# A change to a kernel

A Trainium2 kernel in raw Bass. Each change is traced through the code before it is run; then its result is given, and at the end why.

## The inputs

From the reference program:

~~~python
D_MODEL = 1024
BATCH = 1
SEQ = 512
DEPTH = 1
D_CONV = D_MODEL // 2
CONV_WIDTH = 31
M_INNER = D_MODEL // 2
M_HEADS = 4
M_HEAD_DIM = M_INNER // M_HEADS
QK_CONV_WIDTH = 4
CHUNK = 64
N_GROUPS = 4
E_PER_GROUP = 8
N_EXPERTS = N_GROUPS * E_PER_GROUP
TOP_K = 2
D_EXPERT = D_MODEL // 2
EXPERT_ROWS = 128
RMS_EPS = 1e-6
LN_EPS = 1e-5
IN_WIDTHS = (D_CONV, D_CONV, M_INNER, M_INNER, M_INNER, M_INNER, M_HEADS, M_HEADS, D_MODEL, D_MODEL)
D_IN = 2 * D_CONV + 4 * M_INNER + 2 * M_HEADS + 2 * D_MODEL
DEPTH_2 = 2
N_A_LAYERS = DEPTH_2 // 2
N_B_LAYERS = DEPTH_2 - N_A_LAYERS
A_HEADS = 8
A_DK = 128
A_DV = 128
A_CONV = 4
A_CHUNK = 64
A_QK = A_HEADS * A_DK
A_V = A_HEADS * A_DV
A_IN = 2 * A_QK + 2 * A_V + 2 * A_HEADS
B_HEADS = 16
B_KV_HEADS = 4
B_GROUP = B_HEADS // B_KV_HEADS
B_DH = 64
B_WINDOW = 128
B_BLOCK = 128
FFN_DIM = 2816
FFN_CONV = 3
EPS = 1e-6
_drawn_inputs = setup_inputs
def setup_inputs(seed=0):
    out = dict(first_inputs(seed))
    for name, value in second_inputs(seed + 1).items():
        if name != "x":
            out[name + "_2"] = value
    return out
def setup_inputs(seed=0):
    import zlib
    import numpy as np
    out = dict(_drawn_inputs(seed))
    spreads = {}
    factors = {'g_norm1': 6.671,
     'conv_dw_b': 5.256,
     'conv_ln_g': 8.0,
     'conv_ln_b': 6.669,
     'qk_conv_b': 7.338,
     'm_norm_g': 8.0,
     'g_norm2': 3.239,
     'b_rg': 8.0,
     'b_re': 8.0,
     'kv_norm_2': 3.631,
     'kv_b_2': 3.668,
     'b_norm_2': 6.147,
     'b_b_q_2': 8.0,
     'b_b_o_2': 9.834,
     'f_conv_b_2': 2.992,
     'b_sinks_2': 7.7}
    for name, (base, spread) in spreads.items():
        noise = np.random.default_rng([zlib.crc32(name.encode()), seed]).standard_normal(out[name].shape)
        drawn = base * np.exp(spread * noise) if base else spread * noise
        out[name] = __import__('jax').numpy.asarray(drawn.astype(out[name].dtype))
    for name, factor in factors.items():
        out[name] = (out[name] * factor).astype(out[name].dtype)
    return out
~~~

## The kernel

This version passes the check below. Parts that the changes do not touch are left out, as marked.

~~~python
from contextlib import ExitStack
import numpy as np
import concourse.bass as bass
from concourse import mybir
ALU = mybir.AluOpType
ACT = mybir.ActivationFunctionType
AX = mybir.AxisListType.X
F32 = mybir.dt.float32
F32R = mybir.dt.float32r
I32 = mybir.dt.int32
P = 128
D = 1024
T = 512
KD = D // P
NT = T // P
# ... lines 16 to 24 left out
HALF, QUARTER = 64, 32
# ... lines 26 to 40 left out
VECS = [("c", 8), ("b_ada", 48), ("g_norm1", 8), ("conv_dw_w", TAPS * 4), ("conv_dw_b", 4), ("conv_ln_g", 4),
        ("conv_ln_b", 4), ("qk_conv_w", 32), ("qk_conv_b", 8), ("m_norm_g", 4), ("g_norm2", 8), ("g_final", 8),
        ("a_norm", 8), ("a_conv_w", 96), ("a_onorm", 1), ("kv_norm", 8), ("kv_b", 2), ("b_norm", 8), ("b_b_q", 8),
# ... lines 44 to 61 left out
UNITS2 = ([f"a_in{i}" for i in range(8)] + ["a_out0", "a_out1"] + [f"up0_{i}" for i in range(FU)]
          + [f"down0_{i}" for i in range(6)] + ["kv", "w_q0", "w_q1", "w_o0", "w_o1"]
          + [f"up1_{i}" for i in range(FU)] + [f"down1_{i}" for i in range(6)])
UNITS = UNITS1 + UNITS2
NU1, NU = len(UNITS1), len(UNITS)
# ... lines 67 to 73 stand in the diff
G_CONV, G_MOUT, G_WOUT, G_AIN, G_AOUT, G_UP0, G_DN0, G_KV, G_WQ, G_WO, G_UP1, G_DN1 = 10, 12, 14, 16, 24, 26, 37, 39, 40, 42, 44, 55
TILE_DONE, UNIT_USED, EMPTIED = [], {}, []
_mm, _ev = 0, {"A": 0, "D": 0, "X": 0}
for _us, _e in GROUPS:
    if _us[0] == "conv_out" and _ev["A"] == 40:
        _ev["A"] += 1
    if _us[0] == "a_out0":
        _ev["X"] += 2 * KD
    for _u in _us[:-1]:
        _mm += 4
        UNIT_USED[_u] = _mm
    TILE_DONE.append([_mm + j + 1 for j in range(4)])
    _mm += 4
    UNIT_USED[_us[-1]] = _mm
    _ev[_e] += 4
    EMPTIED.append((_e, _ev[_e]))
PIECES_IN, PIECES_MIX = 40, 24
PIECES1 = PIECES_IN + PIECES_MIX
MIX_SETS = 2
def tile_done(u, j):
    if UNITS[u] == "kv" and j == 2:
        j = 3
    return UNIT_USED[UNITS[NU1 - 1]] + 4 * (u - NU1) + j + 1
GROUPED = (2, 3, 4, 5, 6)
def sq_count(n):
    return sum(KD + 1 if i in GROUPED else KD for i in range(n))
# ... lines 100 to 106 stand in the diff
    slots = nc.dram_tensor("slot_table", [SLOT_COLS * P, 2], I32, kind="Internal").ap()
    ctx = ExitStack()
    with ctx:
# ... lines 110 to 112 left out
        def S(name):
            if name not in sems:
                sems[name] = ctx.enter_context(nc.semaphore(name))
            return sems[name]
        PS = ctx.enter_context(nc.psum_tensor("PS", [P, 8, 512], F32))
        with ExitStack() as views:
            def view(name, *dims):
                return views.enter_context(nc.sbuf_tensor(name, [P, *dims], F32R))
            h_r = view("h_r", KD, T)
# ... lines 122 to 127 left out
            x_r = view("x_r", KD, T)
        h = sb("h", [P, KD, T])
        ring = sb("ring", [P, 2, 8, 512])
        A = sb("A", [P, 59, 512])
        x = sb("x", [P, KD, T])
        sq = sb("sq", [P, 2, T])
        rstd = sb("rstd", [P, T])
# ... lines 135 to 141 left out
        def V(name, i=0, n=1):
            return vec[:, VOFF[name] + i:VOFF[name] + i + n]
# ... lines 144 to 150 left out
        wif = sb("wif", [P, KD, 64])
# ... lines 152 to 157 left out
        wg = wif
# ... lines 159 to 209 left out
        k_tok = [ring[:, 1, 2 * c:2 * c + 2, :].rearrange("p a (b c) -> p (a b) c", c=P) for c in range(NT)]
# ... lines 211 to 221 left out
        o_tok = by_head(56)
        o_sum, o_std = [sb(f"o_{n}", [P, NT, DH]) for n in ("sum", "std")]
# ... lines 224 to 229 stand in the diff
        x_main, x_rest = A[:, 44:46, :], A[:, 46, 0:KD * QUARTER]
        hid_main, hid_rest, up_rest = A[:, 47, :], A[0:HALF, 48, 0:256], A[0:HALF, 48, 256:512]
        hT_main, hT_rest = A[:, 49, :], A[:, 50, 0:2 * HALF]
        yb = [A[:, 51:53, :], A[0:QUARTER, 53:55, :]]
# ... lines 234 to 250 left out
        def freed(eng, g):
            if g >= 0:
                e, n = EMPTIED[g]
                eng.wait_ge(S({"A": "ev_act", "D": "ev_dve", "X": "xt"}[e]), n)
# ... lines 255 to 296 left out
        def unit_here(eng, name):
            u = UIDX[name]
            eng.wait_ge(S(f"unit{u % 2}"), 16 * (u // 2 + 1))
        @block.sync
        def _(sp):
# ... lines 302 to 310 left out
            def load_first(u):
                sp.dma_start(ring[:, u], wall[u]).then_inc(S(f"unit{u}"), 16)
# ... lines 313 to 316 left out
            sp.dma_start(wif[:], w_if).then_inc(S("small2"), 16)
# ... lines 318 to 327 left out
            for u in range(2, NU1):
# ... lines 329 to 331 left out
                sp.wait_ge(S("mm"), UNIT_USED[UNITS[u - 2]])
                sp.dma_start(ring[:, u % 2], wall[u]).then_inc(S(f"unit{u % 2}"), 16)
            sp.wait_ge(S("mm"), UNIT_USED["in9"])
            sp.dma_start(x[:], xt_in).then_inc(S("x_in"), 16)
            def gate_of(q, j, e):
                sp.dma_start(moe_gate[q][j], e[:, 0].rearrange("a p k n -> p (a k) n")).then_inc(S(f"wg{q}{j}"), 16)
# ... lines 338 to 341 left out
            sp.wait_ge(S("mm"), TILE_DONE[G_MOUT + 1][3])
# ... lines 343 to 347 left out
            sp.wait_ge(S("mm"), UNIT_USED["w_out0"])
            gate_of(1, 0, wexp[2:3])
            sp.wait_ge(S("mm"), UNIT_USED["w_out1"])
# ... lines 351 to 395 left out
            for u in range(NU1, NU1 + 2):
                sp.dma_start(ring[:, u % 2], wall[u]).then_inc(S(f"unit{u % 2}"), 16)
            for j in range(2):
                rwait(sp, S(f"sc{j}"), 32 * n + 16 * NT)
            rwait(sp, S("m_pc"), 2 * PRODUCTS * n)
# ... lines 401 to 408 stand in the diff
                load(u0 + 1)
                with sp.Fori(0, (FU - 3) // 2) as i:
                    for j in range(2):
                        sp.wait_ge(S("mm"), 8 * i + UNIT_USED[UNITS[u0 + j]])
                        sp.dma_start(ring[:, (u0 + j) % 2], wall[bass.ds(2 * i + u0 + 2 + j, 1)].rearrange("a p k n -> p (a k) n")).then_inc(S(f"unit{(u0 + j) % 2}"), 16)
                load(u0 + FU - 1)
            for u in range(NU1 + 2, UIDX["up0_0"]):
                if u == UIDX["a_out1"]:
# ... lines 417 to 419 left out
            for u in range(UIDX["down0_0"], UIDX["w_q1"] + 1):
# ... lines 421 to 423 left out
            for u in range(UIDX["w_q1"] + 1, UIDX["up1_0"]):
                load(u)
            load_up(1)
            for u in range(UIDX["down1_0"], NU):
# ... lines 428 to 432 left out
        def _(pe):
# ... lines 434 to 445 left out
            def norm(n, bank):
                for k in range(KD):
                    pe.wait_ge(S("sq"), sq_count(n) + k + 1)
                    mm(PS[:, bank, :], ones, sq[:, k % 2, :], start=k == 0, stop=k == KD - 1).then_inc(S("sq_used"), 1)
# ... lines 450 to 455 left out
            def norm_total(n):
                pe.wait_ge(S("sq"), sq_count(n + 1))
                mm(PS[:, NORM_BANK[n], :], ones, sq[:, 0, :], start=True, stop=True).then_inc(S("sq_used"), 1)
# ... lines 459 to 492 left out
            def v_rows():
                pe.wait_ge(S("ev_act"), 36)
# ... lines 495 to 498 left out
            def conv_mean():
                pe.wait_ge(S("ev_act"), 38)
# ... lines 501 to 514 left out
            for g in range(10):
# ... lines 516 to 518 left out
                for j in range(4):
# ... lines 520 to 522 left out
                    pe.wait_ge(S("w_lo"), p + 1)
# ... lines 524 to 544 left out
            def head_scores(hd):
                pe.wait_ge(S("ev_act"), 39)
# ... lines 547 to 556 left out
            pe.wait_ge(S("ev_act"), 41)
# ... lines 558 to 578 left out
            def out_tile_of(q, u_hi, u_lo):
                slot, ks, cols = out_piece(q)
                pe.wait_ge(S("w_lo"), PIECES_IN + q + 1)
                w_lo = ring_r[:, slot, ks, cols]
# ... lines 583 to 680 left out
            with pe.Fori(0, n) as d:
                for q in range(2):
                    for j in range(2):
                        pe.wait_ge(S(f"wg{q}{j}"), 16 * d + 16)
# ... lines 685 to 732 left out
            def sgroup(g, rhs, frees=False, sums=None, emptied=None):
                name = GROUPS[g][0][0]
                freed(pe, g - 2)
                for j in range(4):
                    pe.wait_ge(S("w_lo"), split_count(UIDX[name], j))
# ... lines 738 to 746 left out
                    if sums is not None:
                        pe.wait_ge(S("ev_dve"), EMPTIED[g - 1][1] - 4 + j + 1)
                        pe.wait_ge(S("l_sq"), sums + j + 1)
                        mm(PS[:, 4 * ((g + 1) % 2) + j, :], ones, sq[:, (sums + j) % 2, :], start=True, stop=True).then_inc(S("l_mm"), 1)
            def first_tile(g, split, n):
                name = GROUPS[g][0][0]
                freed(pe, g - 2)
                pe.wait_ge(S("w_lo"), split_count(UIDX[name], 0))
# ... lines 755 to 762 left out
            def other_tiles(g, tiles):
                name = GROUPS[g][0][0]
                for j in tiles:
                    pe.wait_ge(S("w_lo"), split_count(UIDX[name], j))
# ... lines 767 to 769 left out
            def a_tile(m):
                pe.wait_ge(S("w_lo"), split_count(NU1 + m // 4, m % 4))
                for k in range(KD):
                    if m == 0:
                        pe.wait_ge(S("h_lo"), KD * (1 + MIX_SETS) + k + 1)
                    last = product(PS[:, m, :], w_split(unit_slot(UNITS[NU1 + m // 4]), k, slice((m % 4) * P, (m % 4 + 1) * P)), h_split(k), k == 0, k == KD - 1)
# ... lines 776 to 792 left out
                last = nc.tensor.transpose(PS[:, 7, 16 * t:16 * t + 16], ab_rows[:, t * P:(t + 1) * P], ident[0:2 * DH, 0:2 * DH])
            last.then_inc(S("ab_mm"), 1)
            pe.wait_ge(S("std"), 4)
# ... lines 796 to 805 stand in the diff
            last.then_inc(S("gc_mm"), 1)
            for t in range(NT):
                for which in range(2):
# ... lines 809 to 822 left out
            def heads(bank, lhs, rhs, sets=(0, 1)):
                for hd in range(4 * sets[0], 4 * sets[-1] + 4):
                    last = mm(PS[:, bank + hd // 4, (hd % 4) * P:(hd % 4 + 1) * P], lhs(hd), rhs(hd), start=True, stop=True)
                return last
            def row_sums(c):
                heads(6 * (c % 2), lambda hd: dl[1][:, c, hd:hd + 1].broadcast_to([P, P]), lambda hd: C("tri_incl")).then_inc(S("d_gc"), 1)
# ... lines 829 to 832 left out
            for c in range(NT):
# ... lines 834 to 837 left out
                if c:
                    pe.wait_ge(S("d_ua"), 2 * c)
                heads(4, lambda hd: A[:, 8 + hd, cols], lambda hd: A[:, hd, cols]).then_inc(S("d_kk"), 1)
# ... lines 841 to 847 stand in the diff
                    for lo in (0, 64):
                        last = mm(PS[lo:lo + 64, c, hd * 32:hd * 32 + 32], inv[c][lo:lo + 32, hd, lo:lo + 64], inv_t[lo:lo + 32, DH * c + hd, 0:32], start=True, stop=True)
                last.then_inc(S("d_lm"), 1)
# ... lines 851 to 918 left out
            def ffn(layer, g_up, g_dn, split, n):
# ... lines 920 to 922 left out
                pe.wait_ge(S("std"), n + 1)
                sgroup(g_up + 1, h_split)
                with pe.Fori(0, (FU - 3) // 2) as i:
                    for j in range(2):
                        pe.wait_ge(S("ev_dve"), 8 * i + EMPTIED[g_up + j][1])
                        for t in range(4):
                            pe.wait_ge(S("w_lo"), 8 * i + split_count(u0 + 2 + j, t))
# ... lines 930 to 933 left out
                for m in range(2):
                    g = g_dn + m
                    freed(pe, g - 2)
                    for ui in range(3):
                        u = UIDX[f"down{layer}_{3 * m + ui}"]
                        nk = 8 if ui < 2 else FT - 16
                        for j in range(4):
                            pe.wait_ge(S("w_lo"), split_count(u, j))
# ... lines 942 to 952 left out
            pe.wait_ge(S("w_lo"), split_count(UIDX["kv"], 3))
# ... lines 954 to 959 left out
            pe.wait_ge(S("std"), 6)
# ... lines 961 to 1023 left out
        def _(act):
            a_ = nc.scalar.activation
            LN_EXP, SIGMOID, SILU = 6, 2, 18
            chain = [0]
            def table(number):
                nc.scalar.add_instruction(mybir.InstLoadActFuncSet(name=nc.get_next_instruction_name(), engine=mybir.EngineType.Activation, act_func_set_id=number))
            def link(ins):
                chain[0] += 1
                ins.then_inc(S("act"), 1)
                act.wait_ge(S("act"), chain[0])
            def inv_sqrt(dst, src, e, scale):
                link(a_(dst, src, ACT.Ln, bias=eps[:, e:e + 1], scale=scale))
                return a_(dst, dst, ACT.Exp, scale=-0.5)
            def norm(n, between=()):
                for k in range(KD):
# ... lines 1039 to 1042 left out
                    if k >= 2 and n not in GROUPED:
                        act.wait_ge(S("sq_used"), used_count(n) + k - 1)
                    a_(A[:, k, :] if n in GROUPED else sq[:, k % 2, :], x[:, k, :], ACT.Square).then_inc(S("sq"), 1)
                if n in GROUPED:
                    act.wait_ge(S("sq_used"), used_count(n) + 1)
                    a_(sq[:, 0, :], PS[:, NORM_BANK[n], :], ACT.Copy).then_inc(S("sq"), 1)
# ... lines 1049 to 1055 stand in the diff
            a_(silc[:], V("c", 0, KD), ACT.Silu).then_inc(S("eps"), 1)
            table(LN_EXP)
            norm(0)
            def ada_rows_out(a):
                act.wait_ge(S("ada_row"), a + 1)
                a_(ada_sums(a), PS[:, ada_bank(a), :], ACT.Copy).then_inc(S("ada_ev"), 1)
            def w_hi_in(p):
                if p < PIECES_IN:
                    g, j = p // 4, p % 4
                    act.wait_ge(S(f"unit{g % 2}"), 16 * (g // 2 + 1))
                    if p >= 2:
                        act.wait_ge(S("mm"), p - 1)
                    a_(in_hi(p), ring[:, g % 2, :, j * P:(j + 1) * P], ACT.Copy).then_inc(S("w_hi"), 1)
            for a in range(4):
                ada_rows_out(a)
            for k in range(KD):
                act.wait_ge(S("h"), k + 1)
                a_(x_r[:, k, :], h[:, k, :], ACT.Copy).then_inc(S("h_hi"), 1)
# ... lines 1074 to 1083 left out
            for g in range(10):
                for j in range(4):
                    p = 4 * g + j
                    w_hi_in(p + 2)
                    act.wait_ge(S("mm"), TILE_DONE[g][j])
                    if p == 24:
                        act.wait_ge(S("ada_used"), 6)
                    a_(A[:, 4 * g + j, :], PS[:, 4 * (g % 2) + j, :], ACT.Copy if g in (0, 2, 3, 4) else ACT.Sigmoid).then_inc(S("ev_act"), 1)
                    if g == 0 and j == 0:
                        ada_rows_out(5)
                    if p == 36:
                        act.wait_ge(S("gT_mm"), 1)
                        a_(A[:, 16:20, :], PS[:, 0:4, :], ACT.Copy).then_inc(S("ev_act"), 1)
                    if p == 37:
                        for n, m in enumerate(HEAD_ORDER):
                            act.wait_ge(S("qk_cv"), n + 1)
                            a_(A[:, 44 + m, :], A[:, 44 + m, :], ACT.Silu).then_inc(S("qk"), 1)
# ... lines 1101 to 1108 left out
            inv_sqrt(rstd[:], PS[:, 3, :], 1, 1.0 / DC).then_inc(S("cl_ev"), 1)
            def out_w_hi(q):
                slot, ks, cols = out_piece(q)
                act.wait_ge(S(f"unit{slot}"), 16 * (UIDX["conv_out"] // 2 + 1))
                if q >= 4:
                    act.wait_ge(S("mm"), out_tile(q - 4))
                a_(out_hi(q), ring[:, slot, ks, cols], ACT.Copy).then_inc(S("w_hi"), 1)
            def last_w_hi(p):
                slot = unit_slot(f"w_out{p // 4}")
                act.wait_ge(S(f"unit{slot}"), 16 * (UIDX["w_out0"] // 2 + 1))
                if p >= 2:
                    act.wait_ge(S("mm"), TILE_DONE[G_WOUT + (p - 2) // 4][(p - 2) % 4])
                a_(in_hi(p), ring[:, slot, :, (p % 4) * P:(p % 4 + 1) * P], ACT.Copy).then_inc(S("w_hi"), 1)
            act.wait_ge(S("gT_ev"), 1)
            for hd in range(MH):
# ... lines 1124 to 1126 left out
                for s in range(NT):
# ... lines 1128 to 1130 left out
                    if s < NT - 1:
                        a_(A[:, 52 + s, (s + 1) * P:T], A[:, 0, (s + 1) * P:T], ACT.Exp, bias=bias).then_inc(S("ml_w"), 1)
                if hd == 0:
                    for i in range(CT):
                        act.wait_ge(S("cl_n"), i + 1)
                        a_(A[:, 40 + i, :], A[:, 40 + i, :], ACT.Silu, bias=V("conv_ln_b", i)).then_inc(S("ya_in"), 1)
# ... lines 1137 to 1141 left out
                for i in HEAD_INPUTS[hd]:
                    act.wait_ge(S("ya_in"), i + 1)
                    a_(h_r[:, i, :], A[:, 40 + i, :], ACT.Copy).then_inc(S("h_hi"), 1)
# ... lines 1145 to 1158 left out
            for hd in range(MH):
                out_w_hi(8 + hd)
                act.wait_ge(S("hm"), hd + 1)
                a_(hid_r[:, 16 + hd, :], A[:, 8 + hd, :], ACT.Copy).then_inc(S("h_hi"), 1)
            for q in range(12, 16):
                out_w_hi(q)
            for k in range(KD):
# ... lines 1166 to 1168 left out
                a_(merged_hi(k), A[:, 24 + k, :], ACT.Copy).then_inc(S("h_hi"), 1)
# ... lines 1170 to 1175 left out
            a_(lgT, PS[:, 4, :], ACT.Copy).then_inc(S("rexp"), 1)
            act.wait_ge(S("logits"), 5)
            inv_sqrt(rstdT[:], PS[:, 7, 64:64 + NT], 0, 1.0 / (QUARTER * D)).then_inc(S("std"), 1)
            act.wait_ge(S("std"), 2)
# ... lines 1180 to 1200 left out
            with act.Fori(0, n) as d:
                for q in range(2):
                    done, turned = 2 * PRODUCTS * d, 8 * d
                    act.wait_ge(S("m_pc"), done + m_done(q, 0))
                    a_(hid_main, PS[:, 3, :], ACT.Silu).then_inc(S("m_sg"), 1)
                    act.wait_ge(S("m_pc"), done + m_done(q, 1))
                    a_(hid_rest, PS[HALF:P, 5, 0:256], ACT.Copy).then_inc(S("m_sg"), 1)
                    act.wait_ge(S("m_h"), 8 * d + (4 * q + 1))
                    a_(hid_rest, hid_rest, ACT.Silu).then_inc(S("m_sg"), 1)
                    act.wait_ge(S("m_pc"), done + m_done(q, 3))
                    a_(up_rest, PS[HALF:P, 5, 0:256], ACT.Copy).then_inc(S("m_sg"), 1)
                    act.wait_ge(S("m_tr"), turned + (4 * q + 3))
                    a_(hT_main, PS[:, 3, :], ACT.Copy).then_inc(S("m_ht"), 1)
# ... lines 1214 to 1216 left out
                    a_(yb[0], PS[:, 6:8, :], ACT.Copy).then_inc(S("m_y0"), 1)
# ... lines 1218 to 1222 left out
            def w_hi(u, j, load_count=None, free_count=None, slot=None):
                slot = u % 2 if slot is None else slot
                act.wait_ge(S(f"unit{slot}"), 16 * (u // 2 + 1) if load_count is None else load_count)
                if free_count is not None or u > NU1:
                    act.wait_ge(S("mm"), tile_done(u - 1, j) if free_count is None else free_count)
                a_(w_hi_r[:, :, j * P:(j + 1) * P], ring[:, slot, :, j * P:(j + 1) * P], ACT.Copy).then_inc(S("w_hi"), 1)
            def h_hi(ready, count, src=None, dst=None):
                for k in range(KD):
                    act.wait_ge(S(ready), count - KD + k + 1)
                    a_((h_hi_r if dst is None else dst)[:, k, :], h[:, k, :] if src is None else A[:, src + k, :], ACT.Copy).then_inc(S("h_hi"), 1)
            def x_hi(n, gain_name, first=0, dst=h_hi_r, free=None):
                for k in range(KD):
# ... lines 1235 to 1237 left out
                    a_(dst[:, k, :], x[:, k, :], ACT.Identity, scale=V(gain_name, first + k)).then_inc(S("h_hi"), 1)
# ... lines 1239 to 1247 left out
            def sum_out(i):
# ... lines 1249 to 1251 left out
                a_(l_sum[i], PS[:, 4 * ((i // 4 + 1) % 2) + i % 4, :], ACT.Copy).then_inc(S("l_ev"), 1)
            for m in range(24):
                if m == 4:
# ... lines 1255 to 1265 left out
                    table(SILU)
                for p in ([9] if m == 0 else [8 + m // 2 + 1] if m in (2, 4, 6) else [m + 5] if 8 <= m < 23 else []):
                    w_hi(NU1 + p // 4, p % 4)
# ... lines 1269 to 1274 left out
                act.wait_ge(S("ev_dve"), EMPTIED[G_AIN][1] - 4 + m + 1)
                u = A[:, m if m < 16 else 30 + m, :]
                a_(u, u, ACT.Silu).then_inc(S("a_silu"), 1)
                if m >= 9:
                    sum_out(m - 9)
                if m == 17:
                    table(LN_EXP)
                    for i in range(8):
                        act.wait_ge(S("l_ev"), i + 1)
                        a_(l_sum[i], l_sum[i], ACT.Ln, bias=eps[:, 0:1]).then_inc(S("l_ln"), 1)
                    for i in range(8):
                        act.wait_ge(S("l_ln"), i + 1)
# ... lines 1287 to 1300 stand in the diff
                            act.wait_ge(S("l_ev"), i + 1)
                            a_(l_sum[i], l_sum[i], ACT.Ln, bias=eps[:, 0:1]).then_inc(S("l_ln"), 1)
                        for i in range(8, 16):
                            act.wait_ge(S("l_ln"), i + 1)
                            a_(l_sum[i], l_sum[i], ACT.Exp, scale=-0.5).then_inc(S("l_r"), 1)
                        table(SILU)
            table(LN_EXP)
            def heads_of(bank):
                return PS[:, bank:bank + 2, :].rearrange("p a (b c) -> p (a b) c", c=P)
            act.wait_ge(S("gc"), 1)
            a_(dl[4][:], dl[2][:], ACT.Exp).then_inc(S("eg"), 1)
            for t in range(NT):
                b = 4 * (t % 2)
                act.wait_ge(S("vk_mm"), 2 * t + 1)
                a_(v_tok[t], heads_of(b), ACT.Copy).then_inc(S("vt"), 1)
                act.wait_ge(S("vk_mm"), 2 * t + 2)
                a_(k_tok[t], heads_of(b + 2), ACT.Copy).then_inc(S("kt"), 1)
# ... lines 1318 to 1323 left out
            for c in range(NT):
                if c + 1 < NT:
                    row_factor(c + 1)
                act.wait_ge(S("d_arg"), c + 1)
                a_(attn[c], attn[c], ACT.Exp).then_inc(S("d_D"), 1)
                act.wait_ge(S("d_ua"), 2 * c + 1)
# ... lines 1330 to 1335 stand in the diff
            for c in range(NT):
                act.wait_ge(S("d_lm"), c + 1)
                for lo in (32, 96):
                    last = a_(q5[lo:lo + 32, c, :], PS[lo:lo + 32, c, 0:256], ACT.Copy)
                last.then_inc(S("d_la"), 1)
            for c in range(NT):
                act.wait_ge(S("d_lm"), NT + c + 1)
                for lo in (0, 64):
                    a_(inv[c][lo:lo + 32, :, lo + 32:lo + 64], PS[lo:lo + 32, 4 + c, 0:256].rearrange("p (a b) -> p a b", b=32), ACT.Copy, scale=-1.0).then_inc(S("d_la"), 1)
# ... lines 1345 to 1350 stand in the diff
                for hd in range(4 * s, 4 * s + 4):
                    last = a_((rstd if s else sub_t)[:, (hd % 4) * P:(hd % 4 + 1) * P], PS[:, 2 * (c % 2) + s, (hd % 4) * P:(hd % 4 + 1) * P], ACT.Square, accum_out=o_sum[:, c, hd:hd + 1])
                if s:
# ... lines 1354 to 1357 left out
            def o_hi(c):
                cols = slice(c * P, (c + 1) * P)
                act.wait_ge(S("o"), 2 * c + 2)
                a_(hid_r[:, 0:DH, cols], h[:, :, cols], ACT.Copy).then_inc(S("h_hi"), 2)
            for c in range(NT):
                for s in range(2):
# ... lines 1364 to 1366 left out
                    a_(sq[:, s, :], PS[:, 4 + s, :], ACT.Copy).then_inc(S("d_vs"), 1)
                if c:
                    o_factor(c - 1)
                w_hi(u, c)
# ... lines 1371 to 1384 left out
            def ffn(layer, g_up):
                ev0 = EMPTIED[g_up][1] - 4
                u0 = UIDX[f"up{layer}_0"]
                def unit(u, par, i):
# ... lines 1389 to 1392 left out
                    for j in range(2):
                        act.wait_ge(S("ev_dve"), 4 * u + ev0 + j + 1)
                        t = A[:, 22 + 4 * par + j, :]
                        a_(t, t, ACT.Silu).then_inc(S("f_act"), 1)
                        next_hi(2 + j)
                def hidden(tiles):
                    for t in tiles:
                        act.wait_ge(S("f_hid"), FT * layer + t + 1)
                        a_(hidden_hi(t), A[:, t, :], ACT.Copy).then_inc(S("f_hi"), 1)
# ... lines 1402 to 1408 left out
                act.wait_ge(S("mm"), UNIT_USED[f"up{layer}_{FU - 1}"])
# ... lines 1410 to 1429 left out
            def features_out(u):
                b, g = u // KVH, u % KVH
                act.wait_ge(S("at_ot"), u + 1)
                a_(h[:, 2 * g:2 * g + 2, b * P:(b + 1) * P], PS[:, 6 + u % 2, 256:512].rearrange("p (a b) -> p a b", b=P), ACT.Copy).then_inc(S("at_o"), 1)
            def block_hi(b):
                cols = slice(b * P, (b + 1) * P)
                act.wait_ge(S("at_o"), KVH * (b + 1))
                a_(h_hi_r[:, :, cols], h[:, :, cols], ACT.Copy).then_inc(S("h_hi"), 2)
# ... lines 1438 to 1440 left out
            for u in range(ATT):
# ... lines 1442 to 1449 left out
                a_(dst, src, ACT.Copy).then_inc(S("at_pt"), 1)
# ... lines 1451 to 1467 left out
        def _(dve):
            chain = [0]
            ts, tt, stt, cp = nc.vector.tensor_scalar, nc.vector.tensor_tensor, nc.vector.scalar_tensor_tensor, nc.vector.tensor_copy
            def link(ins):
                chain[0] += 1
                ins.then_inc(S("dve"), 1)
                dve.wait_ge(S("dve"), chain[0])
# ... lines 1475 to 1480 left out
            def w_lo_in(upto):
                while pieces[0] < upto:
# ... lines 1483 to 1485 left out
                    dve.wait_ge(S("w_hi"), p + 1)
                    tt(ring_r[:, p // 4 % 2, :, cols], ring[:, p // 4 % 2, :, cols], in_hi(p).bitcast(F32), ALU.subtract).then_inc(S("w_lo"), 1)
# ... lines 1488 to 1505 left out
            def mod_ev(first, n, bank):
                cols = slice(4 * first, 4 * (first + n))
                dve.wait_ge(S("ada_sum"), first + n)
                tt(mod[:, cols], PS[:, bank, cols], V("b_ada", 4 * first, 4 * n), ALU.add).then_inc(S("mod_ev"), 1)
# ... lines 1510 to 1512 left out
            def norm(n, g, dst, done):
                dve.wait_ge(S("std"), n + 1)
                for k in range(KD):
                    stt(dst[:, k, :], x[:, k, :], g[:, k:k + 1], rstd[:], ALU.mult, ALU.mult).then_inc(S(done), 1)
            dve.wait_ge(S("std"), 1)
            for k in range(KD):
                tt(h[:, k, :], x[:, k, :], rstd[:], ALU.mult).then_inc(S("h_pre"), 1)
# ... lines 1520 to 1600 left out
            def out_w_lo(q):
                slot, ks, cols = out_piece(q)
                dve.wait_ge(S("w_hi"), PIECES_IN + q + 1)
                tt(ring_r[:, slot, ks, cols], ring[:, slot, ks, cols], out_hi(q).bitcast(F32), ALU.subtract).then_inc(S("w_lo"), 1)
            def last_w_lo(p):
                slot, cols = unit_slot(f"w_out{p // 4}"), slice((p % 4) * P, (p % 4 + 1) * P)
# ... lines 1607 to 1636 left out
                dve.wait_ge(S("mm"), out_tile(q))
# ... lines 1638 to 1714 left out
            dve.wait_ge(S("std"), 2)
# ... lines 1716 to 1771 left out
            for f in range(FIXED):
                dve.wait_ge(S("rank"), 2 + f)
                tt(idx[:, f, 0, :], PS[:, 5 + 2 * f, 0:2], C("nobody"), ALU.add).then_inc(S("posi"), 1)
                tt(idx[0:QUARTER, f, 1, :], PS[0:QUARTER, 4 + 2 * f, 0:2], C("nobody")[0:QUARTER], ALU.add).then_inc(S("posi"), 1)
# ... lines 1776 to 1823 left out
            def w_lo(u, j, count=None, slot=None):
                slot = u % 2 if slot is None else slot
                dve.wait_ge(S("w_hi"), split_count(u, j) if count is None else count)
                cols = slice(j * P, (j + 1) * P)
                tt(ring_r[:, slot, :, cols], ring[:, slot, :, cols], w_hi_r[:, :, cols].bitcast(F32), ALU.subtract).then_inc(S("w_lo"), 1)
# ... lines 1829 to 1833 left out
            for t in range(NT):
# ... lines 1835 to 1838 left out
                stt(yy, y2[:, 0:D], wtok[:, 0, t:t + 1], yy, ALU.mult, ALU.add).then_inc(S("y_sum"), 1)
# ... lines 1840 to 1857 left out
            def x_lo(split, ks, gain_name, first=0, dst=h_r, top=h_hi_r, free=None):
                for k in ks:
# ... lines 1860 to 1862 left out
                    stt(dst[:, k, :], x[:, k, :], V(gain_name, first + k), top[:, k, :].bitcast(F32), ALU.mult, ALU.subtract).then_inc(S("h_lo"), 1)
            def last_residual(g, split, gain_name, first, next_unit, bias_of=None, free=None):
# ... lines 1865 to 1868 left out
                w_lo(next_unit, 3)
                h_sets[0] += 1
            h_sets[0] += 1
            w_lo(NU1 + 1, 0)
            dve.wait_ge(S("ab_mm"), 1)
            cp(ab_rows, PS[0:2 * DH, 4, :]).then_inc(S("ab_ev"), 1)
            w_lo(NU1 + 1, 1)
            norm(2, V("g_final", 0, KD), x, "xt")
            w_lo(NU1 + 1, 2)
# ... lines 1878 to 1884 stand in the diff
                if m == 1:
                    dve.wait_ge(S("ab_mm"), 2)
                    pab = PS[:, 7, 0:64].rearrange("p (a b) -> p a b", b=16)
                    link(cp(ab[:, :, 0:DH], pab[:, :, 0:DH]))
                    tt(ab[:, :, DH:2 * DH], pab[:, :, DH:2 * DH], R("a_gate")[:, 0:DH].rearrange("p (a b) -> p a b", a=1).broadcast_to([P, NT, DH]),
                       ALU.add).then_inc(S("ab_ev"), 1)
                if m == 8:
# ... lines 1892 to 1897 left out
                    stt(dl[1][:], dl[1][:], -1.0, glast[:].rearrange("p (a b) -> p a b", a=1).broadcast_to([P, NT, DH]), ALU.mult, ALU.mult).then_inc(S("g"), 1)
                for p in ([9 + m // 2] if m in (1, 3, 5, 7) else [m + 4] if m > 8 else []):
                    w_lo(NU1 + p // 4, p % 4)
                dve.wait_ge(S("mm"), TILE_DONE[g][m % 4])
                dst = A[:, m if m < 16 else 30 + m, :]
                z = A[:, 16 + m % 2, :]
                link(tt(z, PS[:, 4 * (g % 2) + m % 4, :], token_scale, ALU.mult))
                conv(dst, z, 4, lambda j: V("a_conv_w", 24 * j + m), None).then_inc(S("ev_dve"), 1)
                if m in (20, 21):
                    for i in range(4 * (m - 20), 4 * (m - 20) + 4):
                        dve.wait_ge(S("l_r"), i + 1)
                        stt(A[:, i, :], A[:, i, :], float(P) ** -0.5, l_sum[i], ALU.mult, ALU.mult).then_inc(S("l_n"), 1)
# ... lines 1910 to 1923 stand in the diff
                return v.rearrange("p a (b c) -> p (a b) c", c=P)
            def m4(v):
                return v.rearrange("p (a b) -> p a b", b=P)
# ... lines 1927 to 1934 left out
            def decay_arg(c):
# ... lines 1936 to 1938 left out
                last.then_inc(S("d_arg"), 1)
# ... lines 1940 to 1985 left out
            def o_gated(c):
                cols = slice(c * P, (c + 1) * P)
                dve.wait_ge(S("d_ot"), c + 1)
                stt(h[:, :, cols], h3(PS[:, 2 * (c % 2):2 * (c % 2) + 2, :]), V("a_onorm"), A[:, 16:24, cols], ALU.mult, ALU.mult).then_inc(S("o"), 1)
# ... lines 1990 to 2011 left out
            def ffn(layer, g_up, g_dn):
# ... lines 2013 to 2016 left out
                def unit(u, par, i):
# ... lines 2018 to 2022 left out
                    for j in range(4):
# ... lines 2024 to 2034 left out
                        stt(t[:, 2:T], z[:, 0:T - 2], col("f_conv_w", 3 * layer * 2 * FT), t[:, 2:T], ALU.mult, ALU.add).then_inc(S("ev_dve"), 1)
                    assert done[0] == LINKS
                    dve.wait_ge(S("ev_dve"), 4 * u + (ev0 + 4))
# ... lines 2038 to 2045 left out
                dve.wait_ge(S("std"), 5 + 2 * layer)
# ... lines 2047 to 2067 left out
            dve.wait_ge(S("std"), 6)
            for j in range(4):
                if j < 2:
                    w_lo(UIDX["w_q0"], j)
                dve.wait_ge(S("mm"), TILE_DONE[G_KV][j])
                src = PS[:, 4 * (G_KV % 2) + j, :]
                if j < 2:
                    link(tt(A[:, 8 + j, :], src, rstd[:], ALU.mult))
                    ts(A[:, 8 + j, :], A[:, 8 + j, :], V("kv_b", j), None, ALU.add).then_inc(S("ev_dve"), 1)
                else:
# ... lines 2078 to 2084 left out
                    last.then_inc(S("ev_dve"), 1)
            for j in (2, 3):
                w_lo(UIDX["w_q0"], j)
            for m in range(2):
                for j in range(4):
                    if m == 0:
                        w_lo(UIDX["w_q1"], j)
                    dve.wait_ge(S("mm"), TILE_DONE[G_WQ + m][j])
                    link(tt(A[:, 4 * m + j, :], PS[:, 4 * ((G_WQ + m) % 2) + j, :], rstd[:], ALU.mult))
                    ts(A[:, 4 * m + j, :], A[:, 4 * m + j, :], V("b_b_q", 4 * m + j), float(HD) ** -0.5, ALU.add, ALU.mult).then_inc(S("ev_dve"), 1)
# ... lines 2095 to 2111 left out
            def rows_scaled(u):
# ... lines 2113 to 2115 left out
                tt(o_rows(u).rearrange("p (a b) -> p a b", b=HD), PS[:, 6 + u % 2, 0:256].rearrange("p (a b) -> p a b", b=HD),
                   sm[1][:, u % 4, :].rearrange("p (a b) -> p a b", b=1).broadcast_to([P, 4, HD]), ALU.mult).then_inc(S("at_on"), 1)
# ... lines 2118 to 2144 left out
        def _(pool):
# ... lines 2146 to 2150 left out
            nc.gpsimd.tensor_tensor(wshift, wrt[:], by_tile(mod[:, 24:24 + KD]), ALU.mult).then_inc(S("wg"), 1)
            for i, half in enumerate((4, 2, 1)):
                pool.wait_ge(S("wg"), i + 1)
                nc.gpsimd.tensor_tensor(wshift[:, 0:half, :], wshift[:, 0:half, :], wshift[:, half:2 * half, :], ALU.add).then_inc(S("wg"), 1)
            pool.wait_ge(S("wg"), 4)
            nc.gpsimd.tensor_tensor(wg[:], wrt[:], by_tile(gm[:, 1, :]), ALU.mult).then_inc(S("wg"), 1)
# ... lines 2157 to 2161 left out
            nc.gpsimd.memset(places[:], 0).then_inc(S("wg"), 1)
            pool.wait_ge(S("ml_h"), MH)
            nc.gpsimd.memset(A[:, 56:59, :], 0.0).then_inc(S("wg"), 1)
            pool.wait_ge(S("wg"), 7)
# ... lines 2166 to 2182 left out
            with pool.Fori(0, n) as d:
                for q in range(2):
# ... lines 2185 to 2193 left out
                    for j in range(2):
                        rwait(pool, S(f"m_y{j}"), 2 * d + (q + 2))
                        pool.indirect_dma_start(y_asg, bass.IndirectOffsetOnAxis(ap=sidx[0:rows_of[j], q, j, 1:2], axis=0),
                                                yb[j].rearrange("p a b -> p (a b)"), None, bounds_check=2 * T - 1,
# ... lines 2198 to 2203 stand in the diff
                nc.gpsimd.tensor_copy(g_last[:, c, :], row_exp[c % 2][:, :, P - 1])
                pool.wait_ge(S("d_kk"), 2 * c + 2)
                nc.gpsimd.tensor_tensor(q_dec[:, :, cols], q_dec[:, :, cols], row_exp[c % 2], ALU.mult).then_inc(S("d_qk"), 1)
                pool.wait_ge(S("d_dl"), c + 1)
                pool.wait_ge(S("ke"), c + 1)
                nc.gpsimd.tensor_tensor(k_tok[c], k_tok[c], dl[5][:, c, :].rearrange("p (a b) -> p a b", b=1).broadcast_to([P, DH, P]), ALU.mult).then_inc(S("d_qk"), 1)
# ... lines 2210 to 2215 stand in the diff
def feat(v):
    return np.ascontiguousarray(v.reshape(-1, P).T)
def pack(I):
    g = {k: np.asarray(v) for k, v in I.items()}
    w_in, ada = g["w_in"][0], g["w_ada"][0]
    wall = np.zeros((NU, P, 8, 512), np.float32)
    def put(name, *slabs):
        o = 0
        for s in slabs:
            wall[UIDX[name], :, o:o + s.shape[1]] = s
# ... lines 2226 to 2232 left out
    for m in range(2):
# ... lines 2234 to 2236 left out
        wq = g["b_w_q_2"][0].reshape(D, 2, 2, 4, HD)[:, m].transpose(0, 2, 1, 3).reshape(D, 512)
        put(f"w_q{m}", slab(wq, 0, 8, 0))
    for i in range(8):
        put(f"a_in{i}", slab(g["a_w_in_2"][0], 0, 8, 512 * i))
# ... lines 2241 to 2253 left out
    wif = np.zeros((P, KD, 64), np.float32)
# ... lines 2255 to 2299 left out
~~~

## The check

Each version is built for the chip and then run in the instruction-level simulator with its race detector on. The run must end, and the outputs must be finite and agree with the reference within bounds. A version can fail by a data race, a semaphore race, a deadlock, NaN or inf, wrong values, a read of memory that it has not written, or a refusal by the build. The simulator fills memory that was never written with NaN and refuses most reads of bytes that still belong to an earlier tile.

## Change 1, to the kernel above

~~~diff
--- before.py
+++ after.py
@@ -67,7 +67,7 @@
 UIDX = {n: i for i, n in enumerate(UNITS)}
 GROUPS = ([([f"in{i}"], "A") for i in range(10)] + [(["conv_out"], "D")] * 2 + [(["m_out"], "D")] * 2
           + [(["w_out0"], "X"), (["w_out1"], "X")]
-          + [([f"a_in{i}"], "D") for i in range(8)] + [(["a_out0"], "X"), (["a_out1"], "X")]
+          + [([f"a_in{i}"], "D") for i in range(7)] + [(["a_in7"], "A")] + [(["a_out0"], "X"), (["a_out1"], "X")]
           + [([f"up0_{i}"], "D") for i in range(FU)] + [([f"down0_{3 * m + i}" for i in range(3)], "X") for m in range(2)]
           + [(["kv"], "D"), (["w_q0"], "D"), (["w_q1"], "D"), (["w_o0"], "X"), (["w_o1"], "X")]
           + [([f"up1_{i}"], "D") for i in range(FU)] + [([f"down1_{3 * m + i}" for i in range(3)], "X") for m in range(2)])
@@ -100,7 +100,7 @@
 def used_count(n):
     return sum(2 if i in GROUPED else KD if i != 1 else 0 for i in range(n))
 def split_count(u, j):
-    return PIECES1 + 4 * (u - NU1) + j + 1
+    return PIECES1 + 4 * (u - NU1 - (u > UIDX["a_in7"])) + j + 1
 def build(nc, xt_in, wada, wall, wexp, w_if, w_router, w_ab, vecs, rows, b_if, cst_in, ints, att_bias, out_t):
     f_tok = nc.dram_tensor("h2_tokens", [T, D], F32, kind="Internal").ap()
     y_asg = nc.dram_tensor("y_assignments", [2 * T, D], F32, kind="Internal").ap()
@@ -224,6 +224,8 @@
         l_sum = [A[:, u, :] for u in (24, 25, 26, 27, 28, 29, 54, 55, 56, 57, 58)] + [rstd[:]] + [A[:, u, :] for u in (24, 25, 26, 27)]
         g_last = ab[:, :, 0:DH]
         token_scale = A[:, 23, :]
+        late_scale = wif[:].rearrange("p a b -> p (a b)")
+        LATE_BANKS = (6, 7, 0, 1)
         moe_up, moe_dn = [A[:, 0:8], A[:, 32:40]], [A[:, 24:32], h[:]]
         moe_gate = [[A[:, 8:16], A[:, 16:24]], [ring[:, 0], ring[:, 1]]]
         xg = [[A[:, 40:42, :], A[0:QUARTER, 42:44, :]], [A[:, 55:57, :], A[0:QUARTER, 57:59, :]]]
@@ -401,8 +403,13 @@
             for t in range(NT):
                 sp.dma_start(A[:, 4 * t:4 * t + 4, :], y_asg.rearrange("(t p c) d -> t p (c d)", p=P, c=2)[t]).then_inc(S(f"to_A{t}"), 16)
             def load(u):
-                sp.wait_ge(S("mm"), UNIT_USED[UNITS[u - 2]])
-                sp.dma_start(ring[:, u % 2], wall[u]).then_inc(S(f"unit{u % 2}"), 16)
+                if UNITS[u] in ("a_in7", "a_out0"):
+                    sp.wait_ge(S("mm"), UNIT_USED[UNITS[u - 1]])
+                    slot = 0
+                else:
+                    sp.wait_ge(S("mm"), UNIT_USED[UNITS[u - 2]])
+                    slot = u % 2
+                sp.dma_start(ring[:, slot], wall[u]).then_inc(S(f"unit{u % 2}"), 16)
             def load_up(layer):
                 u0 = UIDX[f"up{layer}_0"]
                 load(u0)
@@ -796,10 +803,10 @@
             a_tile(6)
             pe.wait_ge(S("ab_ev"), 3)
             a_tile(7)
-            for g in range(2, 8):
+            for g in range(2, 7):
                 sgroup(G_AIN + g, h_split, sums=4 * (g - 2) if g < 6 else None, emptied=4 * (g - 3) if 3 <= g < 7 else None)
+            freed(pe, G_AIN + 5)
             freed(pe, G_AIN + 6)
-            freed(pe, G_AIN + 7)
             pe.wait_ge(S("g"), 1)
             for c in range(NT):
                 last = mm(PS[:, 7, 8 * c:8 * c + 8], C("tri_incl"), dl[1][:, c, :], start=True, stop=True)
@@ -841,7 +848,14 @@
                 if c + 2 < NT:
                     pe.wait_ge(S("d_arg"), c + 1)
                     row_sums(c + 2)
+            pe.wait_ge(S("wg"), 8)
+            pe.wait_ge(S("d_arg"), NT)
+            for j, bank in enumerate(LATE_BANKS):
+                for k in range(KD):
+                    last = mm(PS[:, bank, :], ring[:, 0, k, j * P:(j + 1) * P], x[:, k, :], start=k == 0, stop=k == KD - 1)
+                last.then_inc(S("mm"), 1)
             pe.wait_ge(S("d_ua"), 2 * NT)
+            freed(pe, G_AIN + 7)
             pe.wait_ge(S("d_X"), 3)
             for c in range(NT):
                 for hd in range(DH):
@@ -1049,7 +1063,7 @@
                 for m in between:
                     w_hi(NU1 + m // 4, m % 4)
                 act.wait_ge(S("sq_used"), used_count(n + 1))
-                inv_sqrt(token_scale if n == 3 else rstd[:], PS[:, NORM_BANK[n], :], 0, 1.0 / (QUARTER * D if n in GROUPED else D)).then_inc(S("std"), 1)
+                inv_sqrt(late_scale if n == 3 else rstd[:], PS[:, NORM_BANK[n], :], 0, 1.0 / (QUARTER * D if n in GROUPED else D)).then_inc(S("std"), 1)
             act.wait_ge(S("small"), 32)
             act.wait_ge(S("eps"), 5)
             a_(sil_rows[:, :, 0:1], V("c", 0, KD).rearrange("p (a b) -> p a b", b=1), ACT.Silu).then_inc(S("eps"), 1)
@@ -1287,14 +1301,11 @@
                         a_(l_sum[i], l_sum[i], ACT.Exp, scale=-0.5).then_inc(S("l_r"), 1)
                     table(SILU)
             sum_out(15)
-            w_hi(NU1 + 7, 0)
-            for g in (6, 7):
+            for g in (6,):
                 for j in range(4):
-                    if g == 6 and j < 3:
-                        w_hi(NU1 + 7, j + 1)
                     act.wait_ge(S("ev_dve"), EMPTIED[G_AIN + g][1] - 3 + j)
-                    u = A[:, 16 + 4 * (g - 6) + j, :]
-                    a_(u, u, ACT.Silu).then_inc(S("ev_act"), 1)
+                    u = A[:, 16 + j, :]
+                    a_(u, u, ACT.Silu)
                     if g == 6 and j == 0:
                         table(LN_EXP)
                         for i in range(8, 16):
@@ -1330,6 +1341,14 @@
                 for lo in range(0, P, 32):
                     last = a_(diag[lo:lo + 32, DH * c:DH * c + DH, :], inv[c][lo:lo + 32, :, lo:lo + 32], ACT.Copy, scale=-1.0)
                 last.then_inc(S("d_D"), 1)
+            table(SILU)
+            for j in range(5):
+                if j < 4:
+                    act.wait_ge(S("mm"), TILE_DONE[G_AIN + 7][j])
+                    a_(A[:, 20 + j, :], PS[:, LATE_BANKS[j], :], ACT.Copy).then_inc(S("ev_act"), 1)
+                if j:
+                    act.wait_ge(S("wg"), 8 + j)
+                    a_(A[:, 19 + j, :], A[:, 19 + j, :], ACT.Silu)
             act.wait_ge(S("d_X"), 1)
             a_(inv_t[32:64, :, 32:64], inv_t[32:64, :, 0:32], ACT.Copy).then_inc(S("d_la"), 1)
             act.wait_ge(S("d_qk"), 2 * NT + 2)
@@ -1345,6 +1364,7 @@
             for c in range(NT):
                 act.wait_ge(S("d_lm"), 4 * NT + c + 1)
                 a_(kw[:, :, c * P:(c + 1) * P], heads_of(2 * (c % 2)), ACT.Copy, scale=-1.0).then_inc(S("d_la"), 1)
+            table(LN_EXP)
             u = UIDX["a_out0"]
             def o_squares(c, s):
                 act.wait_ge(S("d_om"), 2 * c + s + 1)
@@ -1878,7 +1898,7 @@
             w_lo(NU1 + 1, 3)
             w_lo(NU1 + 2, 0)
             dve.wait_ge(S("std"), 4)
-            link(tt(token_scale, token_scale, rstd[:], ALU.mult))
+            link(tt(token_scale, late_scale, rstd[:], ALU.mult))
             tt(ab_rows, ab_rows, token_scale[0:2 * DH, :], ALU.mult).then_inc(S("ab_ev"), 1)
             for m in range(24):
                 g = G_AIN + m // 4
@@ -1910,14 +1930,12 @@
             def gate(i):
                 dve.wait_ge(S("mm"), TILE_DONE[G_AIN + 6 + i // 4][i % 4])
                 tt(A[:, 16 + i, :], PS[:, 4 * ((G_AIN + 6 + i // 4) % 2) + i % 4, :], token_scale, ALU.mult).then_inc(S("ev_dve"), 1)
+            dve.wait_ge(S("ev_dve"), EMPTIED[G_AIN + 5][1])
             for j in range(4):
-                w_lo(NU1 + 7, j)
                 gate(j)
             for i in range(8, 16):
                 dve.wait_ge(S("l_r"), i + 1)
                 tt(A[:, i, :], A[:, i, :], l_sum[i], ALU.mult).then_inc(S("l_n"), 1)
-            for i in range(4, 8):
-                gate(i)
             def per_head(v, n=DH):
                 return v.rearrange("p (a b) -> p a b", b=1).broadcast_to([P, n, P])
             def h3(v):
@@ -2198,6 +2216,8 @@
                                                 oob_is_err=False).then_inc(S(f"sc{j}"), 16)
             for q in range(2):
                 rwait(pool, S(f"xg{q}"), 32 * n + 32)
+            pool.wait_ge(S("unit1"), 16 * (UIDX["a_in7"] // 2 + 1))
+            nc.gpsimd.tensor_tensor(ring[:, 0], ring[:, 0], V("a_norm", 0, KD).rearrange("p (a b) -> p a b", b=1).broadcast_to([P, KD, T]), ALU.mult).then_inc(S("wg"), 1)
             for c in range(NT):
                 cols = slice(c * P, (c + 1) * P)
                 pool.wait_ge(S("d_eg"), c + 1)
@@ -2210,6 +2230,9 @@
             pool.wait_ge(S("d_qk"), 2 * NT)
             nc.gpsimd.memset(q5, 0.0).then_inc(S("d_qk"), 1)
             nc.gpsimd.memset(inv_t[0:32, :, 32:64], 0.0).then_inc(S("d_qk"), 1)
+            for j in range(4):
+                pool.wait_ge(S("ev_act"), EMPTIED[G_AIN + 7][1] - 3 + j)
+                nc.gpsimd.tensor_tensor(A[:, 20 + j, :], A[:, 20 + j, :], late_scale, ALU.mult).then_inc(S("wg"), 1)
 NORM_BANK = [0, 4, 5, 6, 4, 0, 4, 4]
 def slab(w, k0, nk, c0, nc_=512):
     return w[k0 * P:(k0 + nk) * P, c0:c0 + nc_].reshape(nk, P, nc_).transpose(1, 0, 2)
~~~

### Trace

**1. Hunks in order.**
- GROUPS: a_in7 becomes an "A" group (ev_act instead of ev_dve).
- split_count: skips a_in7's four pieces for later units.
- Names: `late_scale` is a view of `wif`; LATE_BANKS is 6, 7, 0, 1.
- SP `load`: a_in7 and a_out0 both go to slot 0, each waiting for the unit before.
- PE: sgroup for g = 2..6 only; frees G+5 and G+6; a late product after the chunk loop, then freed(G+7).
- ACT norm 3 writes late_scale. The g = 7 Silus, the w_hi calls and the ev_act increments go; a late evacuation with Silu and two table loads come in.
- DVE: token_scale is made from late_scale; w_lo of a_in7 and gates 4..7 go; an ev_dve wait is added.
- Pool: scales ring slot 0 by a_norm, then A[20..23] by late_scale.

**2. Counters.** The "A" count is 40, plus 1 at conv_out, so EMPTIED[G_AIN+7] = ("A", 45). ACT issues 40 evacuations and the copy behind `gT_mm`, 41, and now four late copies: 42..45. Pool waits `EMPTIED[G_AIN + 7][1] - 3 + j` = 42..45, matching. The removed ev_act increments (eight Silus) could have had waiters. The printed waits on ev_act are 36, 38, 39, 41 and EMPTIED values. A literal such as 49 in an omitted line cannot be excluded, but none is printed. ev_dve loses gates 4..7 and the "D" count loses four, so later EMPTIED values agree.

**3. Split pieces.** ACT's `[m + 5] if 8 <= m < 23` ends at m = 22 with p = 27, which is a_in6 piece 3. DVE's `m + 4` ends at m = 23 with 27. Pieces 28..31 are issued by neither engine now. a_out0 piece 0 is therefore number PIECES1 + 28 + 1. The new split_count gives 4*(8-1)+1 = 29 over PIECES1. PE, w_lo and the Fori loops use that function. Closed.

**4. Ring.** The code sets a_out0's split in slot u % 2, and the hunk treats a_in6 and a_out0 as slot 0. With a_in7 odd, its count stays on unit1. The load waits for UNIT_USED["a_in6"], so every reader of slot 0 has finished. Pool waits `16 * (UIDX["a_in7"] // 2 + 1)`, the full count for that DMA, with only one unit1 DMA in flight. a_out0 loads after the late product's fourth tile. a_out1 waits for the same tile and its own omitted condition. Slot 1, which holds k_tok, was last used by a_in5. Does anything else use slot 0 in between? The old code loaded a_out0 there right after a_in6, so no other tenant could have survived there. Closed.

**5. wg counts.** Printed increments: 1, three halves (4), wg (5), places (6), A[56:59] (7), then `wait_ge(S("wg"), 7)`. The ring scaling is 8, which PE awaits. The late multiplies make 9..12. ACT at j = 1 awaits 9, at j = 4 awaits 12, after the copies j and j-1 respectively. Silu on A[19+j] thus follows Pool's multiply of the same tile.

**6. Banks.** row_sums uses 6*(c % 2): chunks 0 and 2 in banks 0, 1; chunks 1 and 3 in 6, 7. Does a reader of chunk 2 or 3 survive `wait_ge(S("d_arg"), NT)`? decay_arg is covered by its increment. row_factor on ACT may also read these banks. PE reuses chunk c's banks after d_arg c+1 alone in the printed lines, and the Trainium skill says two engines on one bank and quadrant collide, so ACT and DVE reads must already be ordered. The body of decay_arg is omitted; the same order then covers chunks 2 and 3. The printed product that increments `d_kk` uses banks 4, 5. Next, PE writes PS[:, c] for c = 0..3, after freed(G+7) = ev_act 45, so banks 0 and 1 have been copied out. Each late tile is one 512-column fp32 bank, and ACT copies one bank while PE fills another. gc in bank 7 follows freed(G+5), whose banks are 4..7; correct.

**7. Arithmetic.** The old tiles used token_scale = norm-3 factor times rstd of norm 2, since the split input preceded norm(2). The late product reads x after `norm(2, V("g_final", 0, KD), x, "xt")`, which already contains g_final and rstd, so only late_scale and a_norm remain. late_scale is not overwritten by the DVE tt, which now writes A[23] only. Whether V("a_norm") is packed plain or with g_final folded in stands in omitted lines. Weight columns j*P.. go to A[20+j], as gates 4..7 did. Operands are fp32 SBUF into fp32 PSUM, legal.

**8. late_scale storage.** wif is [P, 8, 64], 512 elements, matching [P, 512]. Its other printed name is wg, the router weights. ACT passes the logits waits and std 2 before norm 3, so router reads are over. Pool reads it only after ev_act 42, from the same ACT queue. GpSimd operands here are all SBUF; PSUM is read only by ACT.

**9. A[20..23].** token_scale is A[23]; gates 0..3 read it on DVE. ACT's late copy to A[23] follows mm, which follows d_arg NT, later in the DVE queue. The removed w_lo calls separated conv's reads of z in A[16], A[17] from gate(0)'s write; `wait_ge(S("ev_dve"), EMPTIED[G_AIN + 5][1])` replaces them. The late Silus have no increment, yet o_gated waits for d_ot, which rests on later ACT copies (d_la, d_vs); the Trainium skill calls ScalarE strictly FIFO.

**10. Cycles.** ACT at wg 9 needs Pool through its four chunks: d_eg (issued in ACT's earlier loop), d_kk (PE before the late product), d_dl and ke. ACT already needed d_qk 2*NT+2 just after the d_X wait and inv_t copy, so Pool's chunks depended at most on that one copy; nothing printed ties d_dl to it. PE's wg 8 precedes Pool's chunk waits and needs only the a_in7 load. SP, parked on a_out0, is needed by nobody before that product.

**11. Tables.** SILU is loaded before the late Silus and LN_EXP after the kw copies; printed work between is Copy. The earlier g = 6 block ends in SILU, then LN_EXP is loaded before the eg Exp. Closed.

**12. Weighing.** No printed line yields a fault. The riskiest new access is PE writing banks 6, 7, 0, 1 after the chunk loop, closed by d_arg NT on the way in and freed(G_AIN+7) on the way out. Remaining doubts are an omitted ev_act waiter (hang) and the packing of a_norm (values). A pass is the likelier outcome.

Verdict before the run: it passes the check (chance of passing: 73 in 100).

### Result

The version passed the check. It also gave the right result on a Trainium2 chip.

## Why change 1 passed

A near version failed with a data race:

~~~text
RaceCondition: Single-core race (core 0)
WRITE(A) without proper synchronization with prior op READ(A) which is DVE instruction #801, but this WRITE is only synchronized with DVE instructions through #800.
Prior Instruction I-11435 : DVE TensorScalarPtr wait:S[dve]>=398 out=[dt.float32@A_set+27139:[[30208, 128], [1, 509]]] in=[dt.float32@A_set+8704:[[30208, 128], [1, 509]], dt.float32@vec_set+291:[[775, 128], [1, 1]], dt.float32@A_set+27139:[[30208, 128], [1, 509]]] op0=AluOpType.mult reverse0=False op1=AluOpType.add reverse1=False apply_transpose=False is_tensor_scalar_addr=False is_scalar_tensor_tensor=True is_tensor_tensor_scan=False negate_second_output=False  update:S[ev_dve]++1
[cut]
~~~

From that version to this one:

~~~diff
--- before.py
+++ after.py
@@ -1931,4 +1931,5 @@
                 dve.wait_ge(S("mm"), TILE_DONE[G_AIN + 6 + i // 4][i % 4])
                 tt(A[:, 16 + i, :], PS[:, 4 * ((G_AIN + 6 + i // 4) % 2) + i % 4, :], token_scale, ALU.mult).then_inc(S("ev_dve"), 1)
+            dve.wait_ge(S("ev_dve"), EMPTIED[G_AIN + 5][1])
             for j in range(4):
                 gate(j)
~~~

The easiest place to break was the reuse of the `z` tiles. `conv` for m = 22 reads A[16] and for m = 23 reads A[17]; `gate(0)` and `gate(1)` then write A[16] and A[17] on the same engine.

In the kernel before the change, a chain through ACT ordered this. ACT waits on `ev_dve` for m = 23, then issues `w_hi(NU1 + 7, 0)`, and `w_lo(NU1 + 7, j)` on DVE waits for `w_hi` before `gate(j)`. The change removes both, and `gate`'s own `mm` wait did not supply the order in the near version.

`dve.wait_ge(S("ev_dve"), EMPTIED[G_AIN + 5][1])` restores it, because that count equals `EMPTIED[G_AIN][1] - 4 + 24`, reached by the m = 23 convolution.

The near version lacks only this line. Its message names prior read #801: offset 8704 is 17 × 512, A[17]; output 27139 is 53 × 512 + 3, A[53], the m = 23 destination; it increments `ev_dve`. The cut message omits the writer, likely `gate(1)`.

The checker's rule is that issue order on VectorE alone does not order such accesses. The message applies it to a write after a read; the Trainium skill's Vector engine page, which says that the DRAIN is not a data-visibility fence, shows it only for reads after writes.

The trace in hindsight. The forecast was right. Step 9 decided it: it quoted the added `ev_dve` wait as replacing what the removed `w_lo` calls gave.

Step 9 has one false attribution: "conv's reads of z in A[16], A[17] from gate(0)'s write". `gate(0)` writes A[16 + 0]; A[17], the tile in the message, is written by `gate(1)`. It also left the old chain through `ev_dve` and `w_hi` untraced.

The counts in steps 2 (42..45), 3 (27, then 29) and 6 (banks 0, 1, 6, 7 and 4..7) recount correctly. Steps 2, 5, 6 and 7 rested partly on left-out lines: other `ev_act` waiters, `wg` increments, the readers behind `d_arg`, and the packing of `a_norm`. The pass settles these for the checker, and the chip run gave right values.

To carry over. When a change removes work from a Vector queue, check whether the removed instruction's wait on another engine also ordered that queue's own earlier reads before a later overwrite of the same scratch tile, and whether a new wait reaches the last such read.
